# A change to a kernel

A Trainium2 kernel in Tile. Each change is traced through the code before it is run; then its result is given, and at the end why.

## The inputs

From the reference program:

~~~python
D_MODEL = 1024
BATCH = 1
SEQ = 128
DEPTH = 1
DEC_BATCH = 1
DEC_SEQ = 512
PAST_LEN = 256
GRID_W = 64
D_MIX = D_MODEL
D_RWKV = D_MIX // 2
HEAD_A = 64
N_HEADS_A = D_RWKV // HEAD_A
D_FNET = D_MIX // 4
N_FNET_GROUPS = 4
FNET_GW = D_FNET // N_FNET_GROUPS
D_POOL = D_MIX - D_RWKV - D_FNET
POOL_WINDOWS = (2, 4, 8, 16)
POOL_GW = D_POOL // len(POOL_WINDOWS)
DECAY_LORA = 64
AAA_LORA = 64
GATE_LORA = 128
N_DIR = 2
D_FF = 4 * D_MODEL
RMS_EPS = 1e-6
GN_EPS = 64e-5
R_OFF = 0
K_OFF = R_OFF + D_RWKV
V_OFF = K_OFF + D_RWKV
WD_OFF = V_OFF + D_RWKV
AD_OFF = WD_OFF + N_DIR * DECAY_LORA
GD_OFF = AD_OFF + N_DIR * AAA_LORA
SHIFT_END = GD_OFF + GATE_LORA
F_OFF = SHIFT_END
P_OFF = F_OFF + D_FNET
D_IN = P_OFF + D_POOL
kernel_name = "hybrid_rwkv7_fnet_pool_prefix_dit_step"
F32 = jnp.float32
_drawn_inputs = setup_inputs
def setup_inputs(seed: int = 0) -> dict:
    key = jax.random.key(seed)
    ks = jax.random.split(key, 32)
    nrm = lambda k, shape, s: jax.random.normal(k, shape, F32) * s
    D = D_MODEL
    return {
        "x_prompt": nrm(ks[0], (BATCH, SEQ, D), 1.0),
        "x_sample": nrm(ks[1], (DEC_BATCH, DEC_SEQ, D), 1.0),
        "state_wkv": nrm(ks[2], (DEC_BATCH, DEPTH, N_DIR, N_HEADS_A, HEAD_A, HEAD_A), 0.5),
        "c": nrm(ks[3], (DEC_BATCH, D), 1.0),
        "c_ctx": nrm(ks[4], (D,), 1.0),
        "w_ada": nrm(ks[5], (DEPTH, D, 6 * D), 0.5 * D ** -0.5),
        "b_ada": nrm(ks[6], (DEPTH, 6 * D), 0.02),
        "norm1_g": 1.0 + nrm(ks[7], (DEPTH, D), 0.05),
        "w_in": nrm(ks[8], (DEPTH, D, D_IN), D ** -0.5),
        "mu_shift": jax.random.uniform(ks[9], (DEPTH, SHIFT_END), F32),
        "w0": jax.random.uniform(ks[10], (DEPTH, N_DIR, D_RWKV), F32, -6.0, -1.0),
        "w_up": nrm(ks[11], (DEPTH, N_DIR, DECAY_LORA, D_RWKV), 0.1 * DECAY_LORA ** -0.5),
        "a0": nrm(ks[12], (DEPTH, N_DIR, D_RWKV), 0.1),
        "a_up": nrm(ks[13], (DEPTH, N_DIR, AAA_LORA, D_RWKV), 0.1 * AAA_LORA ** -0.5),
        "g_up": nrm(ks[14], (DEPTH, GATE_LORA, D_RWKV), GATE_LORA ** -0.5),
        "k_k": 0.85 + nrm(ks[15], (DEPTH, D_RWKV), 0.05),
        "k_a": 1.0 + nrm(ks[16], (DEPTH, D_RWKV), 0.05),
        "r_k": nrm(ks[17], (DEPTH, N_HEADS_A, HEAD_A), 0.1),
        "ln_x_w": 1.0 + nrm(ks[18], (DEPTH, D_RWKV), 0.05),
        "ln_x_b": nrm(ks[19], (DEPTH, D_RWKV), 0.02),
        "w_fnet": nrm(ks[20], (DEPTH, N_FNET_GROUPS, FNET_GW, FNET_GW), FNET_GW ** -0.5),
        "w_pool": nrm(ks[21], (DEPTH, len(POOL_WINDOWS), POOL_GW, POOL_GW), POOL_GW ** -0.5),
        "pool_scale": 1.0 + nrm(ks[22], (DEPTH, D_POOL), 0.05),
        "w_out": nrm(ks[23], (DEPTH, D_MIX, D), D_MIX ** -0.5),
        "norm2_g": 1.0 + nrm(ks[24], (DEPTH, D), 0.05),
        "w_ff1": nrm(ks[25], (DEPTH, D, D_FF), D ** -0.5),
        "w_ff2": nrm(ks[26], (DEPTH, D_FF, D), D_FF ** -0.5),
        "final_norm_g": 1.0 + nrm(ks[27], (D,), 0.05),
    }
def setup_inputs(seed=0):
    import zlib
    import numpy as np
    out = dict(_drawn_inputs(seed))
    spreads = {}
    factors = {'state_wkv': 6.341,
     'w_up': 6.604,
     'ln_x_w': 8.0,
     'ln_x_b': 48.388,
     'pool_scale': 8.0,
     'norm2_g': 4.065}
    for name, (base, spread) in spreads.items():
        noise = np.random.default_rng([zlib.crc32(name.encode()), seed]).standard_normal(out[name].shape)
        drawn = base * np.exp(spread * noise) if base else spread * noise
        out[name] = __import__('jax').numpy.asarray(drawn.astype(out[name].dtype))
    for name, factor in factors.items():
        out[name] = (out[name] * factor).astype(out[name].dtype)
    return out
~~~

## The kernel

This version passes the check below. Parts that the changes do not touch are left out, as marked.

~~~python
import math
from contextlib import ExitStack
import numpy as np
import concourse.bass as bass
import concourse.bacc as bacc
import concourse.tile as tile
from concourse import mybir
from concourse.bass_utils import run_bass_kernel_spmd
F32 = mybir.dt.float32
F32R = mybir.dt.float32r
BF16 = mybir.dt.bfloat16
AF = mybir.ActivationFunctionType
ALU = mybir.AluOpType
PSUM = bass.MemoryType.PSUM
P = 128
D = 1024
KB = 8
NP_ = 128
NS = 512
NT = NP_ + NS
HB = NT // 2
C = 64
NCH = NT // C
NJ = 4
DFF = 4096
K_OFF, V_OFF, WD_OFF, AD_OFF, GD_OFF, F_OFF, P_OFF = 512, 1024, 1536, 1664, 1792, 1920, 2176
DECAY = math.exp(-0.5)
F16 = mybir.dt.float16
HR = (slice(0, 64), slice(64, 128))
FB = 0.7
FC = 0.2
ADAR = 6
DN = 256
NA = 512
UG = 4
URG = 0.5
RB = 2
NW = 4
GDP = 3
BL = 3000.0
MR = 0.15
GAP = 50.0
DGAP = 100.0
EPS = 50.0
BP = 3000.0
BE = 0.0
GE = 100.0
LATS = {a + b: 60.0 if a == b else 100.0 for a in "PVSGAD" for b in "PVSGAD"}
SL = 0.5
WB = 3
NPAD = 1
FPO = 4
TA = 4
SR = 0.5
PR = 0.7
LA = 2
LT = 4
PW = 4
DB = 0.0
DC = 0.5
RS = 1024.0
ENGS = (mybir.EngineType.PE, mybir.EngineType.DVE, mybir.EngineType.Activation, mybir.EngineType.Pool)
LEVELS = (1, 2, 4, 8, 16, 32)
GROUPS = (((0, 1), (2, 3, 4, 5), (6, 7, 8, 9)), ((0, 1), (6, 7, 8, 9), (2, 3, 4, 5)))
PV = {}
# ... lines 66 to 70 left out
NPV = _n
def constants():
# ... lines 73 to 90 left out
    def dft(n, scale):
        a = 2 * np.pi * ((np.arange(n)[:, None] * np.arange(n)[None, :]) % n) / n
        return np.cos(a) * scale, np.sin(a) * scale
# ... lines 94 to 98 left out
    c["dft_c"] = np.tile(np.concatenate([c6, -s6], 1), (2, 1)).astype(f)
    def cnt(n, w):
        t = np.arange(n)
        return (np.clip(t + w - w // 2, 0, n) - np.clip(t - w // 2, 0, n)).astype(f)
    rc = []
# ... lines 104 to 108 left out
def bc(ap, n):
    a = ap.unsqueeze(1)
    return a.broadcast_to([ap.shape[0], n, ap.shape[1]])
class Clock:
    FIXED = dict(V=68.0, S=51.0, G=155.0, P=0.0)
    RATE = dict(V=1.04, S=0.83, G=2.1, P=0.0)
    DMA = 2200.0
    BW = 180.0
    BWL = 100.0
    def __init__(self):
        self.free = dict.fromkeys("PVSGD", 0.0)
        self.done, self.used, self.slots = {}, {}, {}
        self.end = 0.0
# ... lines 122 to 136 left out
        if e == "V" and name in ("tensor_scalar", "scalar_tensor_tensor") and a[0].space != PSUM and len(a) < 4:
            return 68.0 + 0.52 * n
        if e == "G" and name != "tensor_tensor":
            return 160.0 + 0.83 * n
        return self.FIXED[e] + self.RATE[e] * n
    def tile(self, x):
        t = x.tensor
        n = t.name
        if n not in self.done:
            self.done[n] = self.used[n] = 0.0, "P"
            m = getattr(t, "tag_meta", None)
            if m is not None:
                q = self.slots.setdefault(t.cap_key, [])
                q.append(n)
                b = t.bufs or m.bufs
                if len(q) > b:
                    self.done[n] = self.used[q[-1 - b]]
        return n
    def note(self, e, name, out, a, k):
        rd = [self.tile(x) for x in list(a) + list(k.values()) if hasattr(x, "tensor")]
        outs = [self.tile(x) for x in (out, k.get("accum_out")) if x is not None]
# ... lines 158 to 161 left out
        if e in "AD":
# ... lines 163 to 166 left out
            else:
                self.free["D"] = at + b / self.BW
        else:
            t = self.free[e] = at + self.cost(e, name, out, a, k)
        for n in outs:
# ... lines 172 to 174 left out
        if e != "A":
            self.end = max(self.end, t)
        return at, t
class Timed:
    def __init__(self, clock, key, eng):
        self.clock, self.key, self.eng = clock, key, eng
    def __getattr__(self, name):
        fn = getattr(self.eng, name)
        key = dict(S="A").get(self.key, "D") if name == "dma_start" else self.key
        def call(out, *a, **k):
            self.clock.note(key, name, out, a, k)
            return fn(out, *a, **k)
        return call
class Task:
    def __init__(self, gen, clock, ready=0.0, **kw):
        self.gen, self.clock, self.ready, self.state = gen, clock, ready, None
        self.__dict__.update(kw)
    def step(self):
        c = self.clock
        c.end = self.ready
        self.state = next(self.gen, "end")
        self.ready = c.end + 50.0
        if isinstance(self.state, (int, float)):
            self.ready += self.state
        elif hasattr(self.state, "tensor"):
            self.ready = c.done[self.state.tensor.name][0] + 50.0
        return self.state != "end"
def build(nc, tc, T):
    es = ExitStack()
    DRAM = bass.MemoryType.DRAM
    clock = Clock()
    V = Timed(clock, "V", nc.vector)
    S = Timed(clock, "S", nc.scalar)
    G = Timed(clock, "G", nc.gpsimd)
    PE = Timed(clock, "P", nc.tensor)
    dma = Timed(clock, "D", nc.sync).dma_start
    mm = PE.matmul
    def pin(start):
        prev = {}
        for i in nc.cur_bb.bb.instructions[start:]:
            if i.engine in ENGS:
                if i.engine in prev:
                    tc.add_manual_dep(i, prev[i.engine], mybir.DependencyInfo(mybir.DependencyClass.NoSync, mybir.DependencyReason.DATA),
                                      reason="program order")
                prev[i.engine] = i.name
    cp = es.enter_context(tc.tile_pool(name="cp", bufs=1))
    wp = es.enter_context(tc.tile_pool(name="wp", bufs=WB))
    dp = es.enter_context(tc.tile_pool(name="dp", bufs=1, space=DRAM))
    psb = es.enter_context(tc.tile_pool(name="psb", bufs=8, space=PSUM))
    def pm():
        return psb.tile([P, 512], F32, tag="b", name="pb")
    ident = cp.tile([P, P], F32, name="ident")
    dma(ident[:], T["ident"])
    ccr = wp.tile([P, 4, P], F32, tag="raw", name="ccr", bufs=RB)[0:16, 0, :]
    dma(ccr, T["cc"])
    prr = wp.tile([P, 4, P], F32, tag="raw", name="prr", bufs=RB)[0:NPV, 0, :]
    dma(prr, T["params"])
    w_in = T["w_in"].rearrange("(kb p) n -> p kb n", p=P)
# ... lines 233 to 235 left out
    def wsplit(src, c0, hf, lo_eng):
        r = wp.tile([P, 4, P], F32, tag="raw", name="raw", bufs=RB)
        dma(r[:], src[:, 4 * hf:4 * hf + 4, c0:c0 + P])
        hi = wp.tile([P, 4, P], F32R, tag="whi", name="whi")
        lo = wp.tile([P, 4, P], F32R, tag="wlo", name="wlo")
        S.copy(hi[:], r[:])
        lo_eng.tensor_tensor(lo[:], r[:], hi[:].bitcast(F32), op=ALU.subtract)
        return hi, lo
    def gemm_steps(pss, w, a, kb, first, last, extra=0):
        hi, lo = w
        ah, al = a
# ... lines 247 to 258 left out
    def gemm_kb(*args):
        for _ in gemm_steps(*args):
            pass
    def gemm(src, c0, a, lo_eng, halves=(0, 1), extra=0):
        pss = [pm(), pm()]
        for n, hf in enumerate(halves):
            w = wsplit(src, c0, hf, lo_eng)
            for i in range(4):
                gemm_kb(pss, w, a, 4 * hf + i, n == 0 and i == 0, n == len(halves) - 1 and i == 3, extra)
        return pss
    prm = cp.tile([P, NPV], F32, name="prm")
# ... lines 270 to 274 left out
    cc = cp.tile([P, 16], F32, name="ccol")
    V.tensor_copy(cc[:], ps0[:, 0:16])
    sgm = cp.tile([P, 16], F32, name="sgm")
    S.activation(sgm[:], cc[:], AF.Tanh, scale=0.5)
    V.tensor_scalar(sgm[:], sgm[:], 0.5, 0.5, op0=ALU.mult, op1=ALU.add)
    sil = cp.tile([P, KB, 32], F32, name="sil")
# ... lines 281 to 283 left out
    def pv(name, i=0, n=1):
        o = PV[name] + i
        return prm[:, o:o + n]
    half = cp.tile([P, 16], F32, name="halfm")
    V.memset(half[:], -0.5)
    mod = cp.tile([P, 48, 2], F32, name="mod")
    def ada_steps(k, pool, bufs, nk):
        for h in range(2):
            ps = pm()
            c0 = k * D + 512 * h
            for k2 in range(KB // nk):
                r = pool.tile([P, nk, 512], F32, tag="raw", name="raw", bufs=bufs)
                dma(r[:], T["w_ada"][nk * k2 * P:nk * (k2 + 1) * P, c0:c0 + 512].rearrange("(a p) n -> p a n", p=P))
                for i in range(nk):
                    kb = nk * k2 + i
                    q = 32 * (kb % 4)
                    for n in range(0, 512, NA):
                        mm(ps[q:q + 32, n:n + NA], sil[:, kb, :], r[:, i, n:n + NA], start=(kb < 4), stop=(kb >= 4), tile_position=(0, q))
                        yield
            asb = wp.tile([P, 512], F32, tag="raw", name="asb", bufs=RB)
            V.tensor_copy(asb[:], ps[:])
            yield
            ps2 = pm()
            for i in range(4):
                PE.transpose(ps2[:, i * P:(i + 1) * P], asb[:, i * P:(i + 1) * P], ident[:])
            yield
            ms = mod[:, 8 * k + 4 * h:8 * k + 4 * h + 4, :]
            V.tensor_reduce(ms, ps2[:].rearrange("p (n q c) -> p n c q", n=4, q=4)[:, :, 0:2, :], axis=mybir.AxisListType.X, op=ALU.add)
            V.tensor_tensor(ms, ms, pv("b_ada", 8 * k + 4 * h, 4).unsqueeze(2).broadcast_to([P, 4, 2]), op=ALU.add)
    def mcol(k, b, which):
        return mod[:, 8 * k + b, which:which + 1]
    gs1 = cp.tile([P, 8, 2], F32, name="gs1")
    gs2 = cp.tile([P, 8, 2], F32, name="gs2")
    def gscale(dst, k, gname):
        for i in range(2):
            V.scalar_tensor_tensor(dst[:, :, i], mod[:, 8 * k:8 * k + 8, i], 1.0, pv(gname, 0, 8), op0=ALU.add, op1=ALU.mult)
    SEG = ((0, slice(0, NP_)), (1, slice(NP_, NT)))
    HALF = [slice(h * HB, (h + 1) * HB) for h in range(2)]
    PCS = (slice(0, 512), slice(512, NT))
    mcs = ExitStack()
    mc = mcs.enter_context(tc.tile_pool(name="mc", bufs=1))
    def const(name, shape, dt=F32):
        return mc.tile(shape, dt, name=name)
# ... lines 327 to 332 left out
    hmu, omu = const("hmu", [P, 15]), const("omu", [P, 15])
    nkk_, hka, oka = const("nkkc", [P, 4]), const("hka", [P, 4]), const("oka", [P, 4])
    hw0 = const("hw0", [P, 16])
    XR = [[const(f"xr{d}{i}", [P, 2, C]) for i in range(3)] for d in range(2)]
    i2, ik, i16 = const("i2", [P, C]), const("ik", [P, C]), const("i16", [P, C], F16)
    th, adt, sg = const("th", [P, NT]), const("adt", [P, NT]), const("sg", [P, NT])
    acs = ExitStack()
    ap_ = acs.enter_context(tc.tile_pool(name="ap", bufs=1, side="right"))
    hh = ap_.tile([P, KB, NT], F32R, name="hhi")
    hl = ap_.tile([P, KB, NT], F32R, name="hlo")
    act1 = (hh, hl)
    pads = [ap_.tile([P, NT + 4], F32, name=f"pad{i}") for i in range(NPAD)]
    xin = [T["x_prompt"]] + [T["x_sample"][i * P:(i + 1) * P] for i in range(4)]
    with tc.tile_pool(name="xp", bufs=1) as xp:
        xt = []
        for t in range(5):
            x = xp.tile([P, D], F32, name=f"x{t}")
            dma(x[:], xin[t])
            xt.append(x)
        for k in (1, 0):
            for _ in ada_steps(k, xp, ADAR, 2):
                pass
        gscale(gs1, 1, "norm1_g")
        xT = xp.tile([P, KB, NT], F32, name="xT")
        for t in range(5):
            sq = xp.tile([P, D], F32, name="sq", bufs=2)
            st = xp.tile([P, 2], F32, name="st", bufs=3)
# ... lines 360 to 369 left out
        for kb in range(KB):
# ... lines 371 to 399 left out
    fpd = [dp.tile([P, NT], F32, name=f"fpd{i}") for i in range(4)]
    ycd = [dp.tile([P, NT], F32, name=f"ycd{i}") for i in range(8)]
    ukd = [[dp.tile([P, NT], F32, name=f"ukd{j}{i}") for i in range(3)] for j in range(NJ)]
    npad = [0]
    def evac(pss, pp):
        S.copy(pp[:, 1:1 + NP_], pss[0][:, 0:NP_])
        S.copy(pp[:, NP_ + 3:HB + 3], pss[0][:, NP_:HB])
        S.copy(pp[:, HB + 3:NT + 3], pss[1][:, 0:HB])
    def shift_a(mi, pp, q):
        G.tensor_tensor(q[:, 0:NP_], pp[:, 0:NP_], pp[:, 2:NP_ + 2], op=ALU.add)
        G.tensor_tensor(q[:, NP_:NT], pp[:, NP_ + 2:NT + 2], pp[:, NP_ + 4:NT + 4], op=ALU.add)
        G.tensor_scalar(q[:], q[:], hmu[:, mi:mi + 1], None, op0=ALU.mult)
    def shift_b(mi, pp, q, out):
        om = omu[:, mi:mi + 1]
        V.scalar_tensor_tensor(out[:, 0:NP_], pp[:, 1:1 + NP_], om, q[:, 0:NP_], op0=ALU.mult, op1=ALU.add)
        V.scalar_tensor_tensor(out[:, NP_:NT], pp[:, NP_ + 3:NT + 3], om, q[:, NP_:NT], op0=ALU.mult, op1=ALU.add)
    def proj(col, mi, out, q):
        pp = pads[npad[0] % len(pads)]
        npad[0] += 1
        evac(gemm(w_in, col, act1, V), pp)
        shift_a(mi, pp, q)
        shift_b(mi, pp, q, out)
    def mm2(lhsT, rhs):
        r = []
        for cs in PCS:
            ps = pm()
            w = cs.stop - cs.start
            mm(ps[:, 0:w], lhsT, rhs[:, cs], start=True, stop=True)
            r.append((cs, ps[:, 0:w]))
        return r
    def fnet(fp):
        dftc = fp.tile([P, P], F32, name="dftc")
        S.dma_start(dftc[:], T["dft_c"])
        dftp = fp.tile([P, 2 * P], F32, name="dftp")
        S.dma_start(dftp[:], T["dft_p"])
        wfn = fp.tile([P, 2, C], F32, name="wfn")
        S.dma_start(wfn[:], T["w_fnet"].rearrange("(b g) c d -> (g c) b d", g=2))
        cw = fp.tile([P, 2, 2, P], F32, name="cw")
        G.memset(cw[:], 0.0)
        yield
        for fb in range(2):
            ps = pm()
            for g in range(2):
                R = HR[g]
# ... lines 444 to 446 left out
            for g in range(2):
                R = HR[g]
                S.copy(cw[R, fb, :, g * C:(g + 1) * C], ps[R, 0:P].rearrange("p (a b) -> p a b", b=C))
        dss = []
        def load(t):
            dss.append(fp.tile([P, 2 * H1], F32, tag="ds", name="ds", bufs=2))
            S.dma_start(dss[-1][:], T["dft_s"][t * P:(t + 1) * P, :])
        H1 = NS // 2 + 1
        load(0)
        load(1)
        for fb in range(2):
            f = fp.tile([P, NT], F32, tag="f", name="f", bufs=2)
            S.dma_start(f[:], fpd[fb][:])
            yield
            gt = fp.tile([P, 5, 2, P], F32, tag="gt", name="gt")
            for t in range(5):
                ps = pm()
                mm(ps[:, 0:256], f[:, t * P:(t + 1) * P], cw[:, fb, :, :].rearrange("p a b -> p (a b)"), start=True, stop=True)
                yield
                S.copy(gt[:, t, :, :].rearrange("p a b -> p (a b)"), ps[:, 0:256])
            y = fp.tile([P, NT], F32, tag="yf", name="yf")
# ... lines 468 to 470 left out
            yield
            S.copy(y[:, 0:NP_], ps[:, 0:P])
            pss = [pm(), pm()]
            for t in range(4):
                ds_ = dss.pop(0)
                for s_ in range(2):
                    mm(pss[s_][:, 0:H1], gt[:, 1 + t, s_, :], ds_[:, s_ * H1:(s_ + 1) * H1], start=t == 0, stop=t == 3)
                    yield
                if t < 2 or fb == 0:
                    load((t + 2) % 4)
            sn = fp.tile([P, H1], F32, tag="sn", name="sn")
            S.copy(sn[:], pss[1][:, 0:H1])
# ... lines 483 to 487 left out
    def pool_mix(fp):
        wpl = fp.tile([P, 2, P], F32, name="wpl")
# ... lines 490 to 492 left out
        for pb in range(2):
            x = fp.tile([P, NT], F32, tag="px", name="px", bufs=2)
            S.dma_start(x[:], fpd[2 + pb][:])
            rc = fp.tile([P, NT], F32, tag="rc", name="rc", bufs=2)
            for g in range(2):
                S.dma_start(rc[64 * g:64 * g + 64, :], T["rcnt"][2 * pb + g:2 * pb + g + 1, :].broadcast_to([64, NT]))
            yield
            wmax = 4 ** (pb + 1)
            hw = wmax // 2
            x3 = x[:, NP_:NT].rearrange("p (a b) -> p a b", b=C)
            def doubling(shape, n, src, sl, tag):
                def new():
                    return fp.tile(shape, F32, tag=tag, name=tag, bufs=2)
# ... lines 506 to 521 left out
            dd = fp.tile([P, NT], F32, tag="dd", name="dd")
# ... lines 523 to 525 left out
            for g in range(2):
                R = HR[g]
# ... lines 528 to 537 left out
            yield
            S.dma_start(ycd[6 + pb][:], x[:])
    mp = mcs.enter_context(tc.tile_pool(name="mp", bufs=1))
    def tmp(tag, w=NT, bufs=1):
        return mp.tile([P, NT], F32, tag=tag, name=tag, bufs=bufs)[:, 0:w]
    def loras():
        proj(WD_OFF, 12, th, th)
        S.activation(th[:], th[:], AF.Tanh)
        for _ in begin(0):
            pass
        proj(AD_OFF, 13, adt, adt)
    KRV = ((K_OFF, 4), (0, 0), (V_OFF, 8))
    def krv(j):
        for i, (off, mi) in enumerate(KRV):
            u = ap_.tile([P, NT], F32, tag="shq", name="shq", bufs=2)
            proj(off + P * j, mi + j, u, u)
            dma(ukd[j][i][:], u[:])
    def rsq_bcast(sq, op0, s1, op1, s2):
        ps = pm()
        for t in range(5):
            mm(ps[:, 2 * t:2 * t + 2], sq[:, t * P:(t + 1) * P], hsel[:], start=True, stop=True)
            yield
        st = mp.tile([P, 20], F32, tag="st", name="st", bufs=2)
        V.tensor_scalar(st[:, 0:10], ps[:, 0:10], s1, s2, op0=op0, op1=op1)
        G.tensor_tensor(st[:, 10:20], st[:, 0:10], half[:, 0:10], op=ALU.pow)
        yield
        A = tmp("sq")
        V.tensor_copy(A.rearrange("p (a b) -> p a b", b=C), st[:, 10:20].unsqueeze(2).broadcast_to([P, 10, C]))
        yield
        r = []
        for cs in PCS:
            ps = pm()
            for t in range(cs.start // P, cs.stop // P):
                PE.transpose(ps[:, t * P - cs.start:(t + 1) * P - cs.start], A[:, t * P:(t + 1) * P], ident[:])
            r.append((cs, ps[:, 0:cs.stop - cs.start]))
        yield
        return r
    def begin(j):
        c = dict(j=j, ydone=set(), kdone=set())
        for i, n in enumerate("krv"):
            c[n] = mp.tile([P, NT], F32, tag="u" + n, name=n, bufs=2)
            S.dma_start(c[n][:], ukd[j][i][:])
        for d in range(2):
            s = mp.tile([P, C], F32, tag="s0", name="s0", bufs=4)
            S.dma_start(s[:], T["state"][d, P * j:P * j + P, :])
            c[d] = dict(s0=s)
        yield
        k, v = c["k"], c["v"]
        sq = tmp("sq")
        S.activation(sq, k[:], AF.Square, scale=pv("k_k", j))
        yield
        nkk = mp.tile([P, NT], F32, tag="nkk", name="nkk", bufs=2)
        rr = yield from rsq_bcast(sq, ALU.max, 1e-24, ALU.mult, 1.0)
        for cs, ps in rr:
            V.scalar_tensor_tensor(nkk[:, cs], k[:, cs], nkk_[:, j:j + 1], ps, op0=ALU.mult, op1=ALU.mult)
        c["nkk"] = nkk
        c["kds"] = mp.tile([P, NT], F32, tag="kds", name="kds", bufs=2)
        c["y"] = mp.tile([P, NT], F32, tag="y", name="y", bufs=2)
        vt = mp.tile([P, 5, 2, C], F32, tag="vt", name="vt", bufs=2)
        for p0, np_ in ((0, 3), (3, 2)):
            ps = pm()
            for a in range(np_):
                for i in range(2):
                    ch = 2 * (p0 + a) + 1 - i
                    mm(ps[HR[i], a * P:(a + 1) * P], v[:, ch * C:(ch + 1) * C], ident[:], start=True, stop=True)
            yield
            S.copy(vt[:, p0:p0 + np_].rearrange("p a h c -> p (a h c)"), ps[:, 0:np_ * P])
        c["vt"] = vt
        c["at"] = clock.end + 300.0
        ctx[j] = c
    def make_sets(pool, n, tag):
        r = []
        for i in range(n):
            o = pool.tile([P, 2, 2, 4 * C], F32, name=f"oop{tag}{i}", bufs=1)
            for q in range(2):
                V.memset(o[HR[1 - q], :, q, 0:C], 0.0)
                V.memset(o[HR[1 - q], :, q, 3 * C:4 * C], 0.0)
            bd = []
            for x in range(3):
                b = pool.tile([P, 4, P], F16, name=f"bd{tag}{i}{x}", bufs=1)
                G.memset(b[:], 0.0)
                bd.append(b)
            r.append((o, bd))
        return r
    nxr = [0, 0]
    ctx, slots, tokens = {}, [], []
    aux, preps, side, slow, gemms = queues = [[] for _ in range(5)]
    then = []
    def task(gen, ready=None, **kw):
        return Task(gen, clock, clock.end if ready is None else ready, **kw)
    def step(q):
        t = q[0]
        if not t.step():
            q.remove(t)
            if q and q is not gemms:
                q[0].ready = max(q[0].ready, t.ready)
    tail = [None]
    lm2 = lmask[:].rearrange("p a b c -> p (a b c)")
    def in_rest():
# ... lines 637 to 639 left out
        loads = [(b[2], hf) for b in blocks for hf in range(2)]
        def load():
            if loads:
                c0, hf = loads.pop(0)
                return wsplit(w_in, c0, hf, V)
        w = load()
        for j, i, off, mi in blocks:
# ... lines 647 to 660 left out
            u = sg if j == -1 else ap_.tile([P, NT], F32, tag="shq", name="shq", bufs=2)
# ... lines 662 to 664 left out
                def finish(i=i, u=u):
                    yield
                    S.dma_start(fpd[i][:], u[:])
            else:
                pp = pads[npad[0] % len(pads)]
                npad[0] += 1
                evac(pss, pp)
                def finish(j=j, i=i, mi=mi, pp=pp, u=u):
                    shift_a(mi, pp, u)
                    yield
                    shift_b(mi, pp, u, u)
                    yield
                    if j == -1:
                        S.activation(sg[:], sg[:], AF.Tanh, scale=0.5)
                        V.tensor_scalar(sg[:], sg[:], 0.5, 0.5, op0=ALU.mult, op1=ALU.add)
                        return
                    S.dma_start(ukd[j][i][:], u[:])
                    yield 3000
                    if i == 2:
                        ready.add(j)
            aux.append(task(finish()))
            yield
    ready = {0}
    def prep(c, d, g, pool, out):
        j, k, r, nkk = c["j"], c["k"], c["r"], c["nkk"]
# ... lines 690 to 694 left out
        c0 = chs[0]
        w = n * C
        cs = slice(c0 * C, c0 * C + w)
        def gtmp(tag, bufs=1):
            return mp.tile([P, 4 * C], F32, tag=tag, name=tag, bufs=bufs)[:, 0:w]
        def c3(ap):
            return ap.rearrange("p (a b) -> p a b", b=C)
        def s4(ap):
            return ap.rearrange("p (a t b) -> p a t b", t=2, b=C)
        ps = pm()
# ... lines 705 to 708 left out
        ps = pm()
# ... lines 710 to 713 left out
        L = gtmp("t1")
# ... lines 715 to 725 left out
        IP = gtmp("t0")
        S.activation(IP, L, AF.Exp, scale=-1.0)
# ... lines 728 to 731 left out
        pc = pool.tile([P, 4], F32, tag="pc", name="pc", bufs=8)
        AR = pool.tile([P, 2, 4, C], F32, tag="AR", name="AR")
        BK = pool.tile([P, 2, 4, C], F32, tag="BK", name="BK")
# ... lines 735 to 745 left out
        if c0 not in c["kdone"]:
# ... lines 747 to 752 left out
    def group(c, d, g, pool, own, pc, AR, BK):
# ... lines 754 to 758 left out
        c0 = chs[0]
        w = n * C
        cs = slice(c0 * C, c0 * C + w)
        def gtile(shape, tag, dt=F32, bufs=None):
            return pool.tile([P] + list(shape), dt, tag=tag, name=tag, **(dict(bufs=bufs) if bufs else {}))
        def s4(ap):
            return ap.rearrange("p (a t b) -> p a t b", t=2, b=C)
        def v4(ps, wd, m=n):
            return ps[:, 0:m * wd].rearrange("p (a b) -> p a b", b=wd)
        EB = gtile([2, 4, 3 * C], "EB")
# ... lines 769 to 775 left out
        U = n2 * 2
        for i in range(2):
            R = HR[i]
            V.tensor_tensor(NB[R, 0:U, i * C:(i + 1) * C].rearrange("p (a h) b -> p h a b", h=2), EB[R, :, i:n:2, 0:C],
                            i2[R].unsqueeze(1).unsqueeze(1).broadcast_to([64, 2, n2, C]), op=ALU.add)
        ps = pm()
# ... lines 782 to 785 left out
        AMV, XF = W1[:, 0], W1[:, 1]
        ps = pm()
# ... lines 788 to 791 left out
        def units():
            for u in range(U):
                for i in range(2):
                    yield u, i, HR[i]
        def diag(lhs, rhs, o=0):
            for u in range(U):
                mm(ps[:, (o + u) * C:(o + u + 1) * C], lhs[:, u, :], rhs(u), start=True, stop=True)
        X = gtile([4, C], "X", F16)
        XT, XN = XTa, XTb
        ps = pm()
# ... lines 802 to 806 left out
        ps = pm()
# ... lines 808 to 815 left out
        for li in range(1, len(LEVELS)):
# ... lines 817 to 826 left out
            if not last:
                X = gtile([4, C], "X", F16)
                XT, XN = XN, XT
# ... lines 830 to 837 left out
        XI = gtile([4, C], "XI", bufs=1)
        V.scalar_tensor_tensor(XI[:, 0:U, :], XF[:, 0, 0:U, :], -RS, bc(ik[:], U), op0=ALU.mult, op1=ALU.add)
        ps = pm()
# ... lines 841 to 846 left out
        ps = pm()
        for u, i, R in units():
            mm(ps[R, u * C:(u + 1) * C], R16[R, u, :], Y16[R, u, :], start=True, stop=True)
        YF = XF[:, 1]
        V.scalar_tensor_tensor(YF[:, 0:U, :], v4(ps, C, U), 1.0 / RS, YF[:, 0:U, :], op0=ALU.mult, op1=ALU.add)
        yield
        ps = pm()
# ... lines 854 to 859 left out
        OO = gtile([2, 4, P], "W1", bufs=NW)
# ... lines 861 to 871 left out
        def nextx():
            x = XR[d][nxr[d] % 3]
            nxr[d] += 1
            return x
# ... lines 876 to 911 left out
        if c0 not in c["ydone"]:
# ... lines 913 to 916 left out
    def post(c):
# ... lines 918 to 920 left out
        for cs, ps in pss:
# ... lines 922 to 929 left out
        for cs, ps in pss:
# ... lines 931 to 934 left out
        for cs, ps in pss:
            V.tensor_tensor(bo[:, cs], ps, c["v"][:, cs], op=ALU.mult)
        V.scalar_tensor_tensor(y[:], y[:], pv("ln_x_b", j), bo, op0=ALU.add, op1=ALU.add)
        pss = mm2(gup[:, P * j:P * j + P], sg)
        yield
        for cs, ps in pss:
            V.tensor_tensor(y[:, cs], ps, y[:, cs], op=ALU.mult)
        yield
        S.dma_start(ycd[j][:], y[:])
    def run_groups(todo):
        todo, left, active, prepared, begun = list(todo), {}, [], [], {0}
        chained = [0.0, 0.0]
# ... lines 947 to 953 left out
        def one_prep(j, g, d):
            tok = tokens.pop(0)
            out = []
            yield from prep(ctx[j], d, g, tok, out)
            prepared.append((j, g, d, tok, out[0], clock.end))
        def gemm_step():
            t = clock.free["P"]
            step(gemms)
            spent[0] += clock.free["P"] - t
        while todo or active or prepared or preps:
# ... lines 964 to 1027 left out
            if a.state == "end":
                active.remove(a)
                left[a.j] -= 1
                if left[a.j] == 0:
                    def close(j=a.j):
                        yield from post(ctx[j])
                        done.add(j)
                    side.append(task(close()))
        while any(queues):
            for q in queues:
                if q:
                    step(q)
    done = set()
    krv(0)
    loras()
    def open_slots(pool, n, tag, ptok, ntok):
        slots.extend((pool, x) for x in make_sets(pool, n, tag))
        tokens.extend([ptok] * ntok)
    pA = mcs.enter_context(tc.tile_pool(name="pA", bufs=3))
    open_slots(pA, 3, "a", mcs.enter_context(tc.tile_pool(name="qA", bufs=TA)), TA)
    def side_pool(name, fn):
        with tc.tile_pool(name=name, bufs=1, side="right") as fp:
            yield from fn(fp)
    def gated(out, ps, h, k, b, in1):
        if h == 0:
            V.scalar_tensor_tensor(out[:, 0:NP_], ps[:, 0:NP_], mcol(k, b, 0), in1[:, 0:NP_], op0=ALU.mult, op1=ALU.add)
            V.scalar_tensor_tensor(out[:, NP_:HB], ps[:, NP_:HB], mcol(k, b, 1), in1[:, NP_:HB], op0=ALU.mult, op1=ALU.add)
        else:
            V.scalar_tensor_tensor(out[:, HB:NT], ps[:, 0:HB], mcol(k, b, 1), in1[:, HB:NT], op0=ALU.mult, op1=ALU.add)
    def out_half():
        w = wsplit(w_out, 0, 1, V)
        for b in range(KB):
            pss = [pm(), pm()]
            for k4 in range(4):
                if k4 == 1 and b + 1 < KB:
                    w2 = wsplit(w_out, (b + 1) * P, 1, V)
                for _ in gemm_steps(pss, w, (late["mh"], late["ml"]), k4, k4 == 0, k4 == 3):
                    yield w[1]
                yield w[1]
            w = w2
            for h in range(2):
                gated(late["x1"][:, b, :], pss[h], h, 2, b, late["x1"][:, b, :])
    late = {}
    es2 = ExitStack()
    def prepare_out():
        rx = es2.enter_context(tc.tile_pool(name="rx", bufs=1, side="right"))
        ra = mcs.enter_context(tc.tile_pool(name="ra", bufs=1, side="right"))
        x1 = late["x1"] = rx.tile([P, KB, NT], F32, name="x1")
        mh = late["mh"] = ra.tile([P, 4, NT], F32R, name="mh")
        ml = late["ml"] = ra.tile([P, 4, NT], F32R, name="ml")
        for kb in range(4):
            yc = ra.tile([P, NT], F32, tag="xq", name="yc", bufs=2)
            S.dma_start(yc[:], ycd[4 + kb][:])
            yield
            S.copy(mh[:, kb, :], yc[:])
            yield
            V.tensor_tensor(ml[:, kb, :], yc[:], mh[:, kb, :].bitcast(F32), op=ALU.subtract)
        for t in range(5):
            x = ra.tile([P, D], F32, tag="xq", name="xq", bufs=2)
            S.dma_start(x[:], xin[t])
            yield
            for q in range(2):
                ps = pm()
                for i in range(4):
                    PE.transpose(ps[:, i * P:(i + 1) * P], x[:, (4 * q + i) * P:(4 * q + i + 1) * P], ident[:])
                yield
                S.copy(x1[:, 4 * q:4 * q + 4, t * P:(t + 1) * P], ps[:].rearrange("p (a b) -> p a b", a=4))
        gemms.append(task(out_half()))
    def second():
        acs.close()
        gemms.extend(task(ada_steps(k, wp, RB, 1)) for k in (2, 4, 3, 5))
        def more():
            yield from side_pool("fp", fnet)
            yield from side_pool("fp2", pool_mix)
            yield from prepare_out()
        slow.append(task(more()))
    start = len(nc.cur_bb.bb.instructions)
    gemms.append(task(in_rest()))
# ... lines 1106 to 1112 left out
    with tc.tile_pool(name="fc", bufs=1) as fc:
        h2h = fc.tile([P, KB, NT + 2], F32R, name="h2h")
        h2l = fc.tile([P, KB, NT + 2], F32R, name="h2l")
        rs = fc.tile([P, NT], F32, name="rs")
        ones = fc.tile([P, 1], F32, name="ones")
# ... lines 1118 to 1121 left out
        with tc.tile_pool(name="mo", bufs=1) as mo:
            mh = mo.tile([P, 4, NT], F32R, name="mh2")
            ml = mo.tile([P, 4, NT], F32R, name="ml2")
            for kb in range(4):
                yc = mo.tile([P, NT], F32, tag="yc", name="yc2", bufs=4)
# ... lines 1127 to 1129 left out
            ssq = mo.tile([P, NT], F32, name="ssq")
            for b in range(KB):
# ... lines 1132 to 1140 left out
                else:
                    sq = mo.tile([P, NT], F32, tag="sq", name="sq", bufs=2)
# ... lines 1143 to 1147 left out
            st = mo.tile([P, 10], F32, name="st2")
            V.tensor_scalar(st[:, 0:5], ps[:, 0:5], 1.0 / D, 1e-6, op0=ALU.mult, op1=ALU.add)
            G.tensor_tensor(st[:, 5:10], st[:, 0:5], half[:, 0:5], op=ALU.pow)
            A = mo.tile([P, 5, P], F32, name="rsb")
# ... lines 1152 to 1157 left out
        with tc.tile_pool(name="ffp", bufs=1) as ffp:
            for q in range(4):
                fh = ffp.tile([P, KB, NT], F32R, tag="fh", name="fh")
                fl = ffp.tile([P, KB, NT], F32R, tag="fl", name="fl")
                for b in range(KB):
                    pss = gemm(w_ff1, (q * KB + b) * P, (h2h, h2l), G, extra=2)
                    sb = ffp.tile([P, 2], F32, tag="sb", name="sb", bufs=3)
                    V.tensor_copy(sb[:], pss[1][:, HB:HB + 2])
                    t = ffp.tile([P, NT], F32, tag="rl", name="rl", bufs=2)
# ... lines 1167 to 1177 left out
        with tc.tile_pool(name="op", bufs=2) as op:
            gf = op.tile([P, D], F32, name="gf", bufs=1)
            dma(gf[:], T["final_g"].broadcast_to([P, D]))
            outs = [T["y_prompt"]] + [T["y_sample"][i * P:(i + 1) * P] for i in range(4)]
            for t in range(5):
                pss = []
                st = op.tile([P, 4], F32, name="st3", bufs=3)
                for q in range(2):
# ... lines 1186 to 1188 left out
                    junk = op.tile([P, 512], F32, tag="junk", name="junk")
# ... lines 1190 to 1194 left out
                o = op.tile([P, D], F32, tag="o", name="o")
# ... lines 1196 to 1218 left out
OUTS = {"y_prompt": (NP_, D), "y_sample": (NS, D), "out_state": (2, 512, C)}
def kernel(**inputs):
    arrays = layout(inputs)
    nc = bacc.Bacc("TRN2", target_bir_lowering=False, num_devices=1)
    T = {}
    for k, v in arrays.items():
        T[k] = nc.dram_tensor(k, v.shape, mybir.dt.from_np(v.dtype), kind="ExternalInput").ap()
    for k, s in OUTS.items():
        T[k] = nc.dram_tensor(k, s, F32, kind="ExternalOutput").ap()
# ... lines 1228 to 1233 left out
~~~

## The check

Each version is built for the chip and then run in the instruction-level simulator with its race detector on. The run must end, and the outputs must be finite and agree with the reference within bounds. A version can fail by a data race, a semaphore race, a deadlock, NaN or inf, wrong values, a read of memory that it has not written, or a refusal by the build. The simulator fills memory that was never written with NaN and refuses most reads of bytes that still belong to an earlier tile. Tile gives a tile its slot at its first write; tiles of one tag take their slots in the order in which the code first writes them, while other ready work may be reordered; a deadlock over slots is found when the kernel is built. The race detector takes semaphore waits and drains, with what follows from them, as order. Queue order serves between TensorE's matmuls and transposes, except in the row-tile case below; on another engine it does not order a compute instruction's write after an earlier compute instruction's read, whatever the distance. It also counts as data races, when nothing orders them, two engines on one PSUM bank and 32-partition quadrant, reads included; two matmuls from different row tiles of one tiling mode into one bank and quadrant; and two Pool instructions in which different Q7 cores both read or both write the same 16 partitions, the cores being counted from each operand's start partition. A wait on an engine's compute instruction covers its earlier compute instructions. Most reads of SBUF or PSUM bytes last written under another tensor's name are refused, padding included.

## Change 1, to the kernel above

~~~diff
--- before.py
+++ after.py
@@ -31,25 +31,25 @@
 FC = 0.2
 ADAR = 6
 DN = 256
-NA = 512
+AH = 3
 UG = 4
 URG = 0.5
 RB = 2
-NW = 4
+NW = 3
 GDP = 3
 BL = 3000.0
 MR = 0.15
 GAP = 50.0
 DGAP = 100.0
 EPS = 50.0
-BP = 3000.0
+BP = 5000.0
 BE = 0.0
 GE = 100.0
 LATS = {a + b: 60.0 if a == b else 100.0 for a in "PVSGAD" for b in "PVSGAD"}
 SL = 0.5
 WB = 3
 NPAD = 1
-FPO = 4
+FPO = 3
 TA = 4
 SR = 0.5
 PR = 0.7
@@ -172,7 +172,7 @@
             self.done[n] = t, e
         for n in rd + outs:
             self.used[n] = max(self.used[n], (t, e))
-        if e != "A":
+        if e not in "AD":
             self.end = max(self.end, t)
         return at, t
 class Timed:
@@ -287,29 +287,40 @@
     half = cp.tile([P, 16], F32, name="halfm")
     V.memset(half[:], -0.5)
     mod = cp.tile([P, 48, 2], F32, name="mod")
-    def ada_steps(k, pool, bufs, nk):
-        for h in range(2):
-            ps = pm()
-            c0 = k * D + 512 * h
-            for k2 in range(KB // nk):
-                r = pool.tile([P, nk, 512], F32, tag="raw", name="raw", bufs=bufs)
-                dma(r[:], T["w_ada"][nk * k2 * P:nk * (k2 + 1) * P, c0:c0 + 512].rearrange("(a p) n -> p a n", p=P))
-                for i in range(nk):
-                    kb = nk * k2 + i
-                    q = 32 * (kb % 4)
-                    for n in range(0, 512, NA):
-                        mm(ps[q:q + 32, n:n + NA], sil[:, kb, :], r[:, i, n:n + NA], start=(kb < 4), stop=(kb >= 4), tile_position=(0, q))
-                        yield
+    def ada_steps(ks, slots, nk, ahead):
+        todo = [(k, h, k2) for k in ks for h in range(2) for k2 in range(KB // nk)]
+        place = {}
+        def load(n):
+            if n < len(todo):
+                k, h, k2 = todo[n]
+                pool, tag, bufs = slots[n % len(slots)]
+                place[n] = pool.tile([P, nk, 512], F32, tag=tag, name="wa", bufs=bufs)
+                c0 = k * D + 512 * h
+                dma(place[n][:], T["w_ada"][nk * k2 * P:nk * (k2 + 1) * P, c0:c0 + 512].rearrange("(a p) n -> p a n", p=P))
+        for n in range(ahead):
+            load(n)
+        for n, (k, h, k2) in enumerate(todo):
+            load(n + ahead)
+            r = place.pop(n)
+            yield r[:]
+            if k2 == 0:
+                ps = pm()
+            for i in range(nk):
+                kb = nk * k2 + i
+                q = 32 * (kb % 4)
+                mm(ps[q:q + 32, :], sil[:, kb, :], r[:, i, :], start=(kb < 4), stop=(kb >= 4), tile_position=(0, q))
+            if k2 < KB // nk - 1:
+                continue
             asb = wp.tile([P, 512], F32, tag="raw", name="asb", bufs=RB)
             V.tensor_copy(asb[:], ps[:])
             yield
             ps2 = pm()
             for i in range(4):
                 PE.transpose(ps2[:, i * P:(i + 1) * P], asb[:, i * P:(i + 1) * P], ident[:])
-            yield
             ms = mod[:, 8 * k + 4 * h:8 * k + 4 * h + 4, :]
             V.tensor_reduce(ms, ps2[:].rearrange("p (n q c) -> p n c q", n=4, q=4)[:, :, 0:2, :], axis=mybir.AxisListType.X, op=ALU.add)
             V.tensor_tensor(ms, ms, pv("b_ada", 8 * k + 4 * h, 4).unsqueeze(2).broadcast_to([P, 4, 2]), op=ALU.add)
+            yield
     def mcol(k, b, which):
         return mod[:, 8 * k + b, which:which + 1]
     gs1 = cp.tile([P, 8, 2], F32, name="gs1")
@@ -349,9 +360,8 @@
             x = xp.tile([P, D], F32, name=f"x{t}")
             dma(x[:], xin[t])
             xt.append(x)
-        for k in (1, 0):
-            for _ in ada_steps(k, xp, ADAR, 2):
-                pass
+        for _ in ada_steps((1, 0), [(xp, "raw", ADAR)], 2, 0):
+            pass
         gscale(gs1, 1, "norm1_g")
         xT = xp.tile([P, KB, NT], F32, name="xT")
         for t in range(5):
@@ -405,20 +415,21 @@
         S.copy(pp[:, 1:1 + NP_], pss[0][:, 0:NP_])
         S.copy(pp[:, NP_ + 3:HB + 3], pss[0][:, NP_:HB])
         S.copy(pp[:, HB + 3:NT + 3], pss[1][:, 0:HB])
-    def shift_a(mi, pp, q):
-        G.tensor_tensor(q[:, 0:NP_], pp[:, 0:NP_], pp[:, 2:NP_ + 2], op=ALU.add)
-        G.tensor_tensor(q[:, NP_:NT], pp[:, NP_ + 2:NT + 2], pp[:, NP_ + 4:NT + 4], op=ALU.add)
-        G.tensor_scalar(q[:], q[:], hmu[:, mi:mi + 1], None, op0=ALU.mult)
+    def shift_a(mi, pp, q, eng):
+        eng.tensor_tensor(q[:, 0:NP_], pp[:, 0:NP_], pp[:, 2:NP_ + 2], op=ALU.add)
+        eng.tensor_tensor(q[:, NP_:NT], pp[:, NP_ + 2:NT + 2], pp[:, NP_ + 4:NT + 4], op=ALU.add)
+        V.tensor_scalar(q[:], q[:], hmu[:, mi:mi + 1], None, op0=ALU.mult)
     def shift_b(mi, pp, q, out):
         om = omu[:, mi:mi + 1]
         V.scalar_tensor_tensor(out[:, 0:NP_], pp[:, 1:1 + NP_], om, q[:, 0:NP_], op0=ALU.mult, op1=ALU.add)
         V.scalar_tensor_tensor(out[:, NP_:NT], pp[:, NP_ + 3:NT + 3], om, q[:, NP_:NT], op0=ALU.mult, op1=ALU.add)
-    def proj(col, mi, out, q):
-        pp = pads[npad[0] % len(pads)]
-        npad[0] += 1
-        evac(gemm(w_in, col, act1, V), pp)
-        shift_a(mi, pp, q)
-        shift_b(mi, pp, q, out)
+    def proj(pool, col, mi, out):
+        pp = pool.tile([P, NT + 4], F32, tag="pp", name="pp", bufs=3)
+        for z in (0, NP_ + 1, NP_ + 2, NT + 3):
+            G.memset(pp[:, z:z + 1], 0.0)
+        evac(gemm(w_in, col, act1, G), pp)
+        shift_a(mi, pp, out, V)
+        shift_b(mi, pp, out, out)
     def mm2(lhsT, rhs):
         r = []
         for cs in PCS:
@@ -436,7 +447,7 @@
         S.dma_start(wfn[:], T["w_fnet"].rearrange("(b g) c d -> (g c) b d", g=2))
         cw = fp.tile([P, 2, 2, P], F32, name="cw")
         G.memset(cw[:], 0.0)
-        yield
+        yield wfn[:]
         for fb in range(2):
             ps = pm()
             for g in range(2):
@@ -457,7 +468,7 @@
         for fb in range(2):
             f = fp.tile([P, NT], F32, tag="f", name="f", bufs=2)
             S.dma_start(f[:], fpd[fb][:])
-            yield
+            yield f[:]
             gt = fp.tile([P, 5, 2, P], F32, tag="gt", name="gt")
             for t in range(5):
                 ps = pm()
@@ -473,6 +484,7 @@
             pss = [pm(), pm()]
             for t in range(4):
                 ds_ = dss.pop(0)
+                yield ds_[:]
                 for s_ in range(2):
                     mm(pss[s_][:, 0:H1], gt[:, 1 + t, s_, :], ds_[:, s_ * H1:(s_ + 1) * H1], start=t == 0, stop=t == 3)
                     yield
@@ -490,13 +502,17 @@
         G.memset(wpl[:], 0.0)
         for g in range(2):
             S.dma_start(wpl[64 * g:64 * g + 64, :, 64 * g:64 * g + 64], T["w_pool"].rearrange("(b g) c d -> g c b d", g=2)[g])
+        xs = []
         for pb in range(2):
-            x = fp.tile([P, NT], F32, tag="px", name="px", bufs=2)
+            x = fp.tile([P, NT], F32, name=f"px{pb}")
             S.dma_start(x[:], fpd[2 + pb][:])
-            rc = fp.tile([P, NT], F32, tag="rc", name="rc", bufs=2)
+            rc = fp.tile([P, NT], F32, name=f"rc{pb}")
             for g in range(2):
                 S.dma_start(rc[64 * g:64 * g + 64, :], T["rcnt"][2 * pb + g:2 * pb + g + 1, :].broadcast_to([64, NT]))
-            yield
+            xs.append((x, rc))
+        for pb in range(2):
+            x, rc = xs.pop(0)
+            yield rc[:]
             wmax = 4 ** (pb + 1)
             hw = wmax // 2
             x3 = x[:, NP_:NT].rearrange("p (a b) -> p a b", b=C)
@@ -540,18 +556,7 @@
     mp = mcs.enter_context(tc.tile_pool(name="mp", bufs=1))
     def tmp(tag, w=NT, bufs=1):
         return mp.tile([P, NT], F32, tag=tag, name=tag, bufs=bufs)[:, 0:w]
-    def loras():
-        proj(WD_OFF, 12, th, th)
-        S.activation(th[:], th[:], AF.Tanh)
-        for _ in begin(0):
-            pass
-        proj(AD_OFF, 13, adt, adt)
     KRV = ((K_OFF, 4), (0, 0), (V_OFF, 8))
-    def krv(j):
-        for i, (off, mi) in enumerate(KRV):
-            u = ap_.tile([P, NT], F32, tag="shq", name="shq", bufs=2)
-            proj(off + P * j, mi + j, u, u)
-            dma(ukd[j][i][:], u[:])
     def rsq_bcast(sq, op0, s1, op1, s2):
         ps = pm()
         for t in range(5):
@@ -572,16 +577,33 @@
             r.append((cs, ps[:, 0:cs.stop - cs.start]))
         yield
         return r
-    def begin(j):
-        c = dict(j=j, ydone=set(), kdone=set())
-        for i, n in enumerate("krv"):
+    def first():
+        with tc.tile_pool(name="pq", bufs=1) as pq:
+            c = {n: mp.tile([P, NT], F32, tag="u" + n, name=n, bufs=2) for n in "krv"}
+            proj(pq, K_OFF, 4, c["k"])
+            proj(pq, WD_OFF, 12, th)
+            S.activation(th[:], th[:], AF.Tanh)
+            b = begin(0, c)
+            while "nkk" not in c:
+                next(b)
+            proj(pq, AD_OFF, 13, adt)
+            proj(pq, 0, 0, c["r"])
+            proj(pq, V_OFF, 8, c["v"])
+            for _ in b:
+                pass
+    def begin(j, c=None):
+        given = c is not None
+        c = c if given else {}
+        c.update(j=j, ydone=set(), kdone=set())
+        for i, n in enumerate("krv" if not given else ""):
             c[n] = mp.tile([P, NT], F32, tag="u" + n, name=n, bufs=2)
             S.dma_start(c[n][:], ukd[j][i][:])
         for d in range(2):
             s = mp.tile([P, C], F32, tag="s0", name="s0", bufs=4)
             S.dma_start(s[:], T["state"][d, P * j:P * j + P, :])
             c[d] = dict(s0=s)
-        yield
+        if not given:
+            yield c["k"][:]
         k, v = c["k"], c["v"]
         sq = tmp("sq")
         S.activation(sq, k[:], AF.Square, scale=pv("k_k", j))
@@ -670,7 +692,7 @@
                 npad[0] += 1
                 evac(pss, pp)
                 def finish(j=j, i=i, mi=mi, pp=pp, u=u):
-                    shift_a(mi, pp, u)
+                    shift_a(mi, pp, u, G)
                     yield
                     shift_b(mi, pp, u, u)
                     yield
@@ -1038,8 +1060,7 @@
                 if q:
                     step(q)
     done = set()
-    krv(0)
-    loras()
+    first()
     def open_slots(pool, n, tag, ptok, ntok):
         slots.extend((pool, x) for x in make_sets(pool, n, tag))
         tokens.extend([ptok] * ntok)
@@ -1075,27 +1096,37 @@
         x1 = late["x1"] = rx.tile([P, KB, NT], F32, name="x1")
         mh = late["mh"] = ra.tile([P, 4, NT], F32R, name="mh")
         ml = late["ml"] = ra.tile([P, 4, NT], F32R, name="ml")
+        loads = [ycd[4 + kb][:] for kb in range(4)] + [x for x in xin]
+        place = []
+        def load():
+            if loads:
+                src = loads.pop(0)
+                place.append(ra.tile([P, D], F32, tag="xq", name="xq", bufs=2))
+                S.dma_start(place[-1][:, 0:src.shape[1]], src)
+        load()
+        load()
         for kb in range(4):
-            yc = ra.tile([P, NT], F32, tag="xq", name="yc", bufs=2)
-            S.dma_start(yc[:], ycd[4 + kb][:])
-            yield
-            S.copy(mh[:, kb, :], yc[:])
-            yield
-            V.tensor_tensor(ml[:, kb, :], yc[:], mh[:, kb, :].bitcast(F32), op=ALU.subtract)
+            yc = place.pop(0)[:, 0:NT]
+            yield yc
+            S.copy(mh[:, kb, :], yc)
+            yield
+            V.tensor_tensor(ml[:, kb, :], yc, mh[:, kb, :].bitcast(F32), op=ALU.subtract)
+            yield
+            load()
         for t in range(5):
-            x = ra.tile([P, D], F32, tag="xq", name="xq", bufs=2)
-            S.dma_start(x[:], xin[t])
-            yield
+            x = place.pop(0)
+            yield x[:]
             for q in range(2):
                 ps = pm()
                 for i in range(4):
                     PE.transpose(ps[:, i * P:(i + 1) * P], x[:, (4 * q + i) * P:(4 * q + i + 1) * P], ident[:])
                 yield
                 S.copy(x1[:, 4 * q:4 * q + 4, t * P:(t + 1) * P], ps[:].rearrange("p (a b) -> p a b", a=4))
+            load()
         gemms.append(task(out_half()))
     def second():
         acs.close()
-        gemms.extend(task(ada_steps(k, wp, RB, 1)) for k in (2, 4, 3, 5))
+        gemms.append(task(ada_steps((2, 4, 3, 5), [(wp, "whi", WB), (wp, "wlo", WB)], 1, AH)))
         def more():
             yield from side_pool("fp", fnet)
             yield from side_pool("fp2", pool_mix)
~~~

### Trace

1. The diff hunk by hunk.
 - Constants: `NA` becomes `AH = 3`; `NW` (bufs of tag "W1") and `FPO` go 4 to 3; `BP` goes 3000 to 5000.
 - `Clock.note`: DMAs no longer move `self.end`.
 - `ada_steps`: one generator over several `k`, tiles "wa" taken from a list of (pool, tag, bufs), loads `ahead` of use, one PSUM bank `ps` per (k, h).
 - First caller: `((1, 0), [(xp, "raw", ADAR)], 2, 0)`.
 - `shift_a` takes an engine, and its scaling moves to V. `proj` takes a pool, a "pp" tile with 3 bufs, and four column memsets.
 - `fnet`: yields carry access patterns, with one more before each `ds_`. `pool_mix`: four separately named tiles, loaded early.
 - `loras` and `krv` go. `first` is added, and `begin` takes a ready dictionary `c`.
 - `finish` passes G to `shift_a`. `krv(0); loras()` becomes `first()`.
 - `prepare_out`: loads two ahead in tag "xq". `second`: one ada task on tags "whi" and "wlo".

2. First caller of `ada_steps`. `todo` has 2·2·4 = 16 entries. With `ahead` 0, trip n does `load(n)`, then `place.pop(n)`. Trip 0 (k=1, h=0, k2=0) takes `ps = pm()` and runs kb 0 and 1 at q = 0 and 32 with start. Trip 3 runs kb 6 and 7 at q = 64 and 96, then reaches `asb`. Trip 15 does the same for k=0, h=1. Each quadrant gets start at kb<4 and adds at kb+4. The matmuls sit in different column tiles over all 128 rows, so the bank is not shared by row tiles. The 16 "raw" tiles go through 6 slots, each released after its own two matmuls. This computes what the old loop did.

3. Second caller: can tags "whi" and "wlo" run out? `todo` has 4·2·8 = 64 entries. Loads 0, 1, 2 take whi, wlo, whi; trip 0 adds load 3 on wlo. Trip n holds n to n+3, two per tag out of `WB` = 3. The last trips skip at `if n < len(todo)`. A [128, 1, 512] F32 tile is 2048 bytes per partition, as [4, 128] F32R is. `step` works on `q[0]`, so `in_rest`, ada and `out_half` do not interleave within `gemms`. The slots suffice.

4. PSUM in that caller: `ps` is held over seven further `yield r[:]` while other queues take banks of the 8. Whether eight others can come between depends on `run_groups`, left out in part. No finding is drawn.

5. `NW` = 3. W1 and OO share the tag, with three groups from `open_slots(pA, 3, ...)`. If each group's W1 is dead before its OO is written, three slots serve three groups. The lines around `OO = gtile(...)` are left out, so whether W1 is still read then cannot be told.

6. `proj`. `evac` writes columns 1–128, 131–322 and 323–642 of pp; the memsets write 0, 129, 130 and 643. `shift_a` reads 0–127, 2–129, 130–641 and 132–643. Every byte read has a writer. The G subtraction in `wsplit` has SBUF operands only, which GpSimd may touch. V now runs `shift_a` with two SBUF inputs from partition 0, one quadrant.

7. `first`, by hand. `c` holds three fresh tiles k, r, v of tags "uk", "ur", "uv"; nothing is written yet. `proj(pq, K_OFF, 4, c["k"])` writes k, the next `proj` writes `th`. Then `b = begin(0, c)` and `while "nkk" not in c: next(b)`.
 With `given` true no DMA fills k, r or v, and `yield c["k"][:]` is skipped. The first `next` does the state DMAs and the Square of k, which is written, and stops at the yield after it. Later calls walk through `rsq_bcast`: five yields in the matmul loop, one after the pow, one after the broadcast copy, one after the transposes.

8. Question: where does the call that sets `c["nkk"]` stop? It resumes after the last yield of `rsq_bcast`, gets `rr`, runs the `scalar_tensor_tensor` pair and does `c["nkk"] = nkk`. No yield stands there. It allocates kds, y and `vt`, enters `for p0, np_ in ((0, 3), (3, 2))`, takes `ps = pm()` and issues `mm(ps[HR[i], a * P:(a + 1) * P], v[:, ch * C:(ch + 1) * C], ident[:], ...)` for a = 0..2, i = 0, 1. Here ch = 1, 0, 3, 2, 5, 4, so columns 0–383 of v are read. Only then comes the `yield` ahead of `S.copy(vt...)`.
 The `while` test is evaluated after that yield, too late to hold the matmuls back.

9. Who writes v before that? The only writer is `proj(pq, V_OFF, 8, c["v"])`, three statements further on in `first`, after the AD and R projections. In the removed order, `krv(0)` projected all three and stored them to `ukd`, and `begin` loaded `c[n]` by DMA before yielding; that DMA is skipped when `given`. So six matmuls read a tile with no earlier write in program order. Dependencies follow traced accesses, so the later `shift_a` write becomes a write after a read and cannot feed them. The tile has not even received its slot, as this comes with the first write. The second trip (p0 = 3, ch = 6 to 9) runs in `for _ in b` after the V projection and would be right.

10. Remaining places.
 - `pool_mix`: px0, px1, rc0, rc1 take what two tags of 2 bufs took, and each is loaded before `yield rc[:]`.
 - `fnet`: `ds_` is popped from a loaded tile, and the next load follows its matmuls; 2 bufs hold.
 - `prepare_out`: "xq" has two loads in flight; each next `load()` comes after the older tile's last read, V's subtraction or S's copy. Columns 0–639 are written and read for yc, 1024 for x. `src.shape[1]` is 640 or 1024.
 - `pq` closes before `pA` opens, and 3·2576 bytes is small.
 - `finish` with G is the earlier shift, except that the scaling is on V.

11. Weighing. The open points on PSUM and NW rest on unseen lines. The read of `c["v"]` ahead of any write is on printed lines, is the same on every schedule and comes early, in the first pair. The forecast is a read of never-written memory, met either when the scheduler finds the tile without a slot or when the simulator sees the bytes.

Verdict before the run: it reads memory that it has not written, or goes out of bounds (chance of passing: 4 in 100).

### Result

The version read memory that it had not written, or went out of bounds.

~~~text
RuntimeError: Attempt to read data for sbuf tensor v_444 (id: 84) accessed memory that's potentially conflicting with
  - x2_134 (line 360, 
~~~

## Trying a fix

Steps 8 and 9 found this fault: `v_444` is the tile `c["v"]`, read by the `vt` matmuls over bytes last used by `x2_134`; the message is cut after line 360. A stop directly behind `c["nkk"] = nkk` keeps the early part and lets V be projected first.

~~~diff
--- before.py
+++ after.py
@@ -614,4 +614,6 @@
             V.scalar_tensor_tensor(nkk[:, cs], k[:, cs], nkk_[:, j:j + 1], ps, op0=ALU.mult, op1=ALU.mult)
         c["nkk"] = nkk
+        if given:
+            yield
         c["kds"] = mp.tile([P, NT], F32, tag="kds", name="kds", bufs=2)
         c["y"] = mp.tile([P, NT], F32, tag="y", name="y", bufs=2)
~~~

The `while` loop now ends with `b` parked before any access to `v`; the AD, R and V projections follow, and only then do the six matmuls run. Other callers of `begin` see no new yield, and no tile is added. The open risk is a deadlock over slots, which the build would find and did not find in change 1, in the new order: the `ps` that `ada_steps` holds across seven waits among 8 PSUM slots, and `NW = 3` where W1 and OO share a tag. Both rest on left-out lines, so passing is likely but not certain. Chance of passing: 77 in 100.

The patched version passed the check.

The run confirms that the build and every check accept the new order; it was not run on a chip. The patch cures the fault: the six early matmuls now follow v's projection. The only order it adds is the one the data needs, that these matmuls come after v's projection, and it gives up no part of the change, since K's normalisation still comes before the AD, R and V projections. `post` reads `sg` with no printed guard that `finish` has filled it; whether a left-out line holds it back cannot be told.

## Why change 1 failed

The deciding rule is the check's: most reads of bytes last written under another tensor's name are refused, and these matmul reads of v are among them. In the original kernel `krv(0)` and the DMAs in `begin` filled v before the first `yield` of `begin`, so the place of later yields did not matter.

By the code, a chip would be harmed too: no printed later line recomputes this `vt`, so its first three pairs would hold values of leftover bytes (not run).

The trace in hindsight. Step 8 decided it, by asking where the call that sets `c["nkk"]` stops; step 9 found v's only writer later. The yields (five, then three), the chunk lists and columns 0 to 383 recount correctly. Step 11 left open whether the build or a read check would object; the message is a refused read. Its "never-written memory" is loose: v had no writer yet, but the message ties the bytes to an earlier tensor. Step 10 names the wrong last reader of the x tiles in `prepare_out`: S's copy reads the bank `ps`, and the last reads of `x` are the four transposes before it. The next `load()` still follows them, so its conclusion holds. The doubts on `NW` = 3 (step 5) and on a bank held across yields (step 4) rested on left-out lines. The patched version keeps both and passes, so in the simulator neither fails there.

To carry over. When a generator is driven until a flag appears, find the next yield after the line that sets the flag: everything up to it runs as well. Check that each tile read there already has its writer, above all where a load was replaced by a projection issued later.
